# GLA score section moved ahead of the rotary blocks, with its temporaries, the retention scores and one drained projection assigned to other pool tags

A Trainium2 kernel in Tile, reviewed for correctness before it was run.

## The reference

~~~python
import jax, jax.numpy as jnp
from jax import lax
import numpy as np
D_MODEL = 1024
BATCH = 1
SEQ = 256
DEPTH = 2
CONV_DIM = 512
CONV_WIDTH = 3
RET_HEADS = 4
RET_HEAD_DIM = 128
RET_DIM = RET_HEADS * RET_HEAD_DIM
GLA_HEADS = 4
GLA_KEY_HEAD_DIM = 64
GLA_VAL_HEAD_DIM = 128
GLA_KEY_DIM = GLA_HEADS * GLA_KEY_HEAD_DIM
GLA_VAL_DIM = GLA_HEADS * GLA_VAL_HEAD_DIM
GLA_GATE_RANK = 16
GLA_GATE_TAU = 16.0
N_BRANCHES = 3
CHUNK = 64
D_FF = (((8 * D_MODEL + 2) // 3 + 255) // 256) * 256
ROPE_BASE = 10000.0
EPS = 1e-6
IN_COLS = 3 * CONV_DIM + 4 * RET_DIM + 2 * GLA_KEY_DIM + 2 * GLA_VAL_DIM + GLA_GATE_RANK + N_BRANCHES * D_MODEL
kernel_name = "hybrid_conv_retention_gla_gated_block"
def rms_norm(x, w):
    xf = x.astype(jnp.float32)
    y = xf * lax.rsqrt(jnp.mean(xf * xf, axis=-1, keepdims=True) + EPS)
    return (y * w.astype(jnp.float32)).astype(x.dtype)
def head_norm(y, w, center):
    b, t, h, d = y.shape
    if center:
        y = y - jnp.mean(y, axis=-1, keepdims=True)
    y = y * lax.rsqrt(jnp.mean(y * y, axis=-1, keepdims=True) + EPS)
    return y.reshape(b, t, h * d) * w.astype(jnp.float32)
def rotary(x, positions):
    half = x.shape[-1] // 2
    inv_freq = ROPE_BASE ** (-jnp.arange(half, dtype=jnp.float32) / half)
    ang = positions.astype(jnp.float32)[..., None] * inv_freq
    cos = jnp.cos(ang)[:, :, None, :]
    sin = jnp.sin(ang)[:, :, None, :]
    x1, x2 = x[..., :half], x[..., half:]
    return jnp.concatenate([x1 * cos - x2 * sin, x2 * cos + x1 * sin], axis=-1)
def to_chunks(x):
    b, t, h, d = x.shape
    return x.reshape(b, t // CHUNK, CHUNK, h, d).transpose(1, 0, 3, 2, 4)
def from_chunks(x):
    nc, b, h, c, d = x.shape
    return x.transpose(1, 0, 3, 2, 4).reshape(b, nc * c, h, d)
def short_conv(u, b_gate, c_gate, conv_w):
    z = c_gate * u
    t = z.shape[1]
    zp = jnp.pad(z, ((0, 0), (CONV_WIDTH - 1, 0), (0, 0)))
    y = sum(conv_w[i] * zp[:, i:i + t, :] for i in range(CONV_WIDTH))
    return b_gate * y
def retention(q, k, v):
    b, t, h, dk = q.shape
    dv = v.shape[-1]
    log_g = jnp.log(1.0 - 2.0 ** (-5.0 - jnp.arange(h, dtype=jnp.float32)))
    idx = jnp.arange(CHUNK, dtype=jnp.float32)
    diff = idx[:, None] - idx[None, :]
    causal = diff >= 0
    decay_mask = jnp.where(causal, jnp.exp(log_g[:, None, None] * jnp.maximum(diff, 0.0)), 0.0)
    q_decay = jnp.exp(log_g[:, None] * (idx + 1.0))[None, :, :, None]
    k_decay = jnp.exp(log_g[:, None] * (CHUNK - 1.0 - idx))[None, :, :, None]
    chunk_decay = jnp.exp(log_g * CHUNK)[None, :, None, None]
    q = q * (dk ** -0.5)
    def step(state, inp):
        qi, ki, vi = inp
        s = jnp.einsum('bhid,bhjd->bhij', qi, ki) * decay_mask
        intra = jnp.einsum('bhij,bhjv->bhiv', s, vi)
        inter = jnp.einsum('bhid,bhdv->bhiv', qi * q_decay, state)
        new_state = state * chunk_decay + jnp.einsum('bhjd,bhjv->bhdv', ki * k_decay, vi)
        return new_state, intra + inter
    state0 = jnp.zeros((b, h, dk, dv), jnp.float32)
    _, out = lax.scan(step, state0, (to_chunks(q), to_chunks(k), to_chunks(v)))
    return from_chunks(out)
def gated_linear_attention(q, k, v, log_a):
    b, t, h, dk = q.shape
    dv = v.shape[-1]
    q = q * (dk ** -0.5)
    tril = jnp.tril(jnp.ones((CHUNK, CHUNK), dtype=bool))[None, None, :, :, None]
    def step(state, inp):
        qi, ki, vi, gi = inp
        cum = jnp.cumsum(gi, axis=2)
        rel = cum[:, :, :, None, :] - cum[:, :, None, :, :]
        pair_decay = jnp.where(tril, jnp.exp(jnp.where(tril, rel, 0.0)), 0.0)
        s = jnp.einsum('bhid,bhjd,bhijd->bhij', qi, ki, pair_decay)
        intra = jnp.einsum('bhij,bhjv->bhiv', s, vi)
        inter = jnp.einsum('bhid,bhdv->bhiv', qi * jnp.exp(cum), state)
        last = cum[:, :, -1:, :]
        new_state = state * jnp.exp(last)[:, :, 0, :, None] + jnp.einsum(
            'bhjd,bhjv->bhdv', ki * jnp.exp(last - cum), vi)
        return new_state, intra + inter
    state0 = jnp.zeros((b, h, dk, dv), jnp.float32)
    _, out = lax.scan(step, state0, (to_chunks(q), to_chunks(k), to_chunks(v), to_chunks(log_a)))
    return from_chunks(out)
def split_columns(proj):
    sizes = ([CONV_DIM] * 3 + [RET_DIM] * 4
             + [GLA_KEY_DIM, GLA_KEY_DIM, GLA_VAL_DIM, GLA_VAL_DIM, GLA_GATE_RANK]
             + [D_MODEL] * N_BRANCHES)
    offsets = [int(o) for o in np.cumsum(sizes)[:-1]]
    return jnp.split(proj, offsets, axis=-1)
def mixer_block(h, positions, w_in, conv_w, ret_gn_w, gla_w_a2, gla_b_a, gla_gn_w,
                w_branch_a, w_branch_b, w_branch_c, w_out):
    bsz, t, _ = h.shape
    proj = (h @ w_in).astype(jnp.float32)
    (cu, cb, cc, rq, rk, rv, rg, gq, gk, gv, gr, ga_down,
     gate_a, gate_b, gate_c) = split_columns(proj)
    y_a = short_conv(cu, cb, cc, conv_w.astype(jnp.float32))
    rq = rotary(rq.reshape(bsz, t, RET_HEADS, RET_HEAD_DIM), positions)
    rk = rotary(rk.reshape(bsz, t, RET_HEADS, RET_HEAD_DIM), positions)
    rv = rv.reshape(bsz, t, RET_HEADS, RET_HEAD_DIM)
    y_b = head_norm(retention(rq, rk, rv), ret_gn_w, center=True) * jax.nn.silu(rg)
    gate_logits = ga_down @ gla_w_a2.astype(jnp.float32) + gla_b_a.astype(jnp.float32)
    log_a = (jax.nn.log_sigmoid(gate_logits) / GLA_GATE_TAU).reshape(bsz, t, GLA_HEADS, GLA_KEY_HEAD_DIM)
    gq = gq.reshape(bsz, t, GLA_HEADS, GLA_KEY_HEAD_DIM)
    gk = gk.reshape(bsz, t, GLA_HEADS, GLA_KEY_HEAD_DIM)
    gv = gv.reshape(bsz, t, GLA_HEADS, GLA_VAL_HEAD_DIM)
    y_c = head_norm(gated_linear_attention(gq, gk, gv, log_a), gla_gn_w, center=False) * jax.nn.silu(gr)
    merged = (jax.nn.sigmoid(gate_a) * (y_a @ w_branch_a.astype(jnp.float32))
              + jax.nn.sigmoid(gate_b) * (y_b @ w_branch_b.astype(jnp.float32))
              + jax.nn.sigmoid(gate_c) * (y_c @ w_branch_c.astype(jnp.float32)))
    return (merged @ w_out.astype(jnp.float32)).astype(h.dtype)
def swiglu(h, w_gate, w_up, w_down):
    return (jax.nn.silu(h @ w_gate) * (h @ w_up)) @ w_down
def setup_inputs(seed: int = 0) -> dict:
    key = jax.random.key(seed)
    ks = jax.random.split(key, 20)
    f32 = jnp.float32
    def normal(k, shape, scale):
        return jax.random.normal(k, shape, f32) * scale
    def gain(k, shape):
        return 1.0 + 0.1 * jax.random.normal(k, shape, f32)
    return {
        "x": normal(ks[0], (BATCH, SEQ, D_MODEL), 1.0),
        "positions": jnp.broadcast_to(jnp.arange(SEQ, dtype=jnp.int32), (BATCH, SEQ)),
        "norm_mix_pre": gain(ks[1], (DEPTH, D_MODEL)),
        "w_in": normal(ks[2], (DEPTH, D_MODEL, IN_COLS), D_MODEL ** -0.5),
        "conv_w": normal(ks[3], (DEPTH, CONV_WIDTH, CONV_DIM), CONV_WIDTH ** -0.5),
        "ret_gn_w": gain(ks[4], (DEPTH, RET_DIM)),
        "gla_w_a2": normal(ks[5], (DEPTH, GLA_GATE_RANK, GLA_KEY_DIM), GLA_GATE_RANK ** -0.5),
        "gla_b_a": normal(ks[6], (DEPTH, GLA_KEY_DIM), 0.1),
        "gla_gn_w": gain(ks[7], (DEPTH, GLA_VAL_DIM)),
        "w_branch_a": normal(ks[8], (DEPTH, CONV_DIM, D_MODEL), CONV_DIM ** -0.5),
        "w_branch_b": normal(ks[9], (DEPTH, RET_DIM, D_MODEL), RET_DIM ** -0.5),
        "w_branch_c": normal(ks[10], (DEPTH, GLA_VAL_DIM, D_MODEL), GLA_VAL_DIM ** -0.5),
        "w_out": normal(ks[11], (DEPTH, D_MODEL, D_MODEL), D_MODEL ** -0.5),
        "norm_mix_post": gain(ks[12], (DEPTH, D_MODEL)),
        "norm_ffn_pre": gain(ks[13], (DEPTH, D_MODEL)),
        "w_ffn_gate": normal(ks[14], (DEPTH, D_MODEL, D_FF), D_MODEL ** -0.5),
        "w_ffn_up": normal(ks[15], (DEPTH, D_MODEL, D_FF), D_MODEL ** -0.5),
        "w_ffn_down": normal(ks[16], (DEPTH, D_FF, D_MODEL), D_FF ** -0.5),
        "norm_ffn_post": gain(ks[17], (DEPTH, D_MODEL)),
    }
def reference(x, positions, norm_mix_pre, w_in, conv_w, ret_gn_w, gla_w_a2, gla_b_a, gla_gn_w,
              w_branch_a, w_branch_b, w_branch_c, w_out, norm_mix_post, norm_ffn_pre,
              w_ffn_gate, w_ffn_up, w_ffn_down, norm_ffn_post):
    for layer in range(DEPTH):
        h = rms_norm(x, norm_mix_pre[layer])
        m = mixer_block(h, positions, w_in[layer], conv_w[layer], ret_gn_w[layer], gla_w_a2[layer],
                        gla_b_a[layer], gla_gn_w[layer], w_branch_a[layer], w_branch_b[layer],
                        w_branch_c[layer], w_out[layer])
        x = x + rms_norm(m, norm_mix_post[layer]).astype(x.dtype)
        h = rms_norm(x, norm_ffn_pre[layer])
        f = swiglu(h, w_ffn_gate[layer], w_ffn_up[layer], w_ffn_down[layer])
        x = x + rms_norm(f, norm_ffn_post[layer]).astype(x.dtype)
    return x
_drawn_inputs = setup_inputs
def setup_inputs(seed=0):
    import zlib
    import numpy as np
    out = dict(_drawn_inputs(seed))
    spreads = {}
    factors = {}
    for name, (base, spread) in spreads.items():
        noise = np.random.default_rng([zlib.crc32(name.encode()), seed]).standard_normal(out[name].shape)
        drawn = base * np.exp(spread * noise) if base else spread * noise
        out[name] = __import__('jax').numpy.asarray(drawn.astype(out[name].dtype))
    for name, factor in factors.items():
        out[name] = (out[name] * factor).astype(out[name].dtype)
    return out
~~~

## The kernel before

This version deadlocked:

~~~text
DeadlockException: Deadlock detected!
Tile cw_395_4090 (needed by I-4091, InstDMACopy from kernel.py::304) is waiting for a slot of tag 'cw' of pool 'p1' (bufs=1); all of that tag's slots are held by cw_27_256.
Tile nw_287_2599 (needed by I-2600, InstDMACopy from kernel.py::136) is waiting for a slot of tag 'nw' of pool 'p1' (bufs=2); all of that tag's slots are held by nw_254_2371, nw_25_251.
Tile S_130_933 (needed by I-934, InstTensorTensor from kernel.py::471) is waiting for a slot of tag 'S' of pool 'p1' (bufs=3); all of that tag's slots are held by S_102_825, S_126_919, S_78_731.
Tile gnw_530_5091 (needed by I-5092, InstDMACopy from kernel.py::297) is waiting for a slot of tag 'gnw' of pool 'p1' (bufs=1); all of that tag's slots are held by gnw_509_4875.
Tile long_158_1239 (needed by I-1240, InstActivation from kernel.py::309) is waiting for a slot of tag 'long' of pool 'p1' (bufs=6); all of that tag's slots are held by long_137_1023, long_138_1025, long_144_1117, long_146_1122, long_31_312, long_37_410.
Tile mm_174_1292 (needed by I-1299, InstMatmult from kernel.py::197) is waiting for a slot of tag 'mm' of pool 'ps' (bufs=3); all of that tag's slots are held by mm_156_1165, mm_157_1166, mm_173_1291.
Tile whi37_1306 (needed by I-1309, InstTensorCopy from kernel.py::91) is waiting for a slot of tag 'whi' of pool 'wp' (bufs=8); all of that tag's slots are held by whi29_1058, whi30_1076, whi31_1094, whi32_1112, whi33_1180, whi34_1198, whi35_1216, whi36_1234.
[cut]
~~~

~~~python
from contextlib import ExitStack
import numpy as np
import concourse.bass as bass
import concourse.tile as tile
from concourse import mybir
from concourse._compat import with_exitstack
F32 = mybir.dt.float32
F32R = mybir.dt.float32r
I32 = mybir.dt.int32
U8 = mybir.dt.uint8
AF = mybir.ActivationFunctionType
ALU = mybir.AluOpType
PSUM = bass.MemoryType.PSUM
P = 128
D = 1024
SEQ = 256
NT = SEQ // P
DEPTH = 2
HEADS = 4
D_FF = 2816
EPS = 1e-6
UW = 1024
XW = 4 * (SEQ + 2)
NSLOT = 8
NRAW = 4
W_AHEAD = 300
URGENT = 600
OFF = dict(cu=0, cb=512, cc=1024, rq=1536, rk=2048, rv=2560, rg=3072, gqk=3584,
           gv=4096, gr=4608, gate_a=5136, gate_b=6160, gate_c=7184)
INV_FREQ_BITS = [
    1065353216, 1063104471, 1061157137, 1059470816, 1058010522, 1056527311, 1054337179, 1052440602,
    1050798235, 1049376004, 1047712804, 1045579757, 1043732615, 1042133056, 1040747895, 1038909397,
    1036831949, 1035032952, 1033475086, 1032126029, 1030116803, 1028093503, 1026341397, 1024824136,
    1023510242, 1021334738, 1019364176, 1017657739, 1016180025, 1014779187, 1012562929, 1010643729,
    1008981770, 1007542573, 1005959600, 1003801108, 1001931932, 1000313292, 998911607, 997151245,
    995049015, 993228559, 991652109, 990286959, 988353832, 986306396, 984533390, 982998030,
    981668463, 979567074, 977573004, 975846211, 974350870, 973033389, 970790694, 968848599,
    967166815, 965710450, 964208660, 962024421, 960132947, 958494999, 957076594, 955395299]
TWO_PI = [6.25, 0.03271484375, 0.000469207763671875, 1.2516975402832031e-06, 3.958120942115784e-09,
          9.094947017729282e-12, 1.1510792319313623e-12]
C_ID, C_DD, C_DO, C_IF, C_M, C_LM, C_END = 0, 128, 640, 1152, 1216, 2368, 3264
def shape_constants():
    i = np.arange(P)
    diff = (i[None, :] - i[:, None]).astype(np.float64)
    c = np.zeros((P, C_END), np.float32)
    c[:, C_ID:C_DD] = np.eye(P)
    for h in range(HEADS):
        g = 1.0 - 2.0 ** (-5.0 - h)
        c[:, C_DD + h * P:C_DD + (h + 1) * P] = np.where(diff >= 0, P ** -0.5 * g ** np.maximum(diff, 0), 0.0)
        c[:, C_DO + h * P:C_DO + (h + 1) * P] = P ** -0.5 * g ** (P + diff)
    c[:, C_IF:C_M] = np.array(INV_FREQ_BITS, np.uint32).view(np.float32)[None, :]
    m = np.zeros((9, P, P))
    tp, t = i[:, None], i[None, :]
    m[0] = tp > t
    for l in range(7):
        b = 1 << l
        mid = (t // (2 * b)) * 2 * b + b
        m[1 + l] = np.where(t >= mid, (tp >= mid) & (tp <= t), (tp > t) & (tp < mid))
    m[8] = tp <= t
    c[:, C_M:C_LM] = (m / 16.0).transpose(1, 0, 2).reshape(P, 9 * P)
    for l in range(7):
        b = 1 << l
        same = (tp // (2 * b)) == (t // (2 * b))
        c[:, C_LM + l * P:C_LM + (l + 1) * P] = same & (tp % (2 * b) < b) & (t % (2 * b) >= b)
    return c
class Weights:
    def __init__(self, tc, raw_pool, pool):
        self.tc, self.nc, self.raw_pool, self.pool = tc, tc.nc, raw_pool, pool
        self.base = tc.cur_priority
        self.units, self.blocks, self.live, self.issued, self.next = [], [], {}, 0, 0
    def add(self, ap2d, r0, nk, c0, n):
        step = UW // n
        us = []
        for k in range(0, nk, step):
            us.append((len(self.units), k))
            self.units.append((ap2d, r0 + k * P, min(step, nk - k), c0, n))
        self.blocks.append(us)
    def issue(self):
        if self.issued == len(self.units):
            return
        u = self.issued
        w, r0, nk, c0, n = self.units[u]
        nc = self.nc
        with self.tc.high_priority(offset=min(W_AHEAD, max(self.tc.cur_priority - self.base, 0))):
            raw = self.raw_pool.tile([P, UW], F32, tag="raw", name=f"raw{u}")
            hi = self.pool.tile([P, UW], F32R, tag="whi", name=f"whi{u}")
            lo = self.pool.tile([P, UW], F32R, tag="wlo", name=f"wlo{u}")
            c = slice(0, nk * n)
            nc.sync.dma_start(out=raw[:, c].rearrange("p (k n) -> p k n", n=n),
                              in_=w[r0:r0 + nk * P, c0:c0 + n].rearrange("(k p) n -> p k n", p=P))
            nc.scalar.copy(hi[:, c], raw[:, c])
            nc.vector.tensor_tensor(lo[:, c], raw[:, c], hi[:, c].bitcast(F32), ALU.subtract)
        self.live[u] = (hi[:, c].rearrange("p (k n) -> p k n", n=n), lo[:, c].rearrange("p (k n) -> p k n", n=n), nk)
        self.issued += 1
    def take(self):
        us = self.blocks[self.next]
        self.next += 1
        return us
    def get(self, u):
        return self.live[u]
    def done(self, n=1):
        for _ in range(n):
            self.issue()
@with_exitstack
def trunk(ctx: ExitStack, tc: tile.TileContext, ins, out):
    nc = tc.nc
    V, A, G, T = nc.vector, nc.scalar, nc.gpsimd, nc.tensor
    const = ctx.enter_context(tc.tile_pool(name="const", bufs=1))
    raw_pool = ctx.enter_context(tc.tile_pool(name="rawp", bufs=NRAW))
    wpool = ctx.enter_context(tc.tile_pool(name="wp", bufs=NSLOT))
    p1 = ctx.enter_context(tc.tile_pool(name="p1", bufs=1))
    sm = ctx.enter_context(tc.tile_pool(name="sm", bufs=4))
    ps = ctx.enter_context(tc.tile_pool(name="ps", bufs=1, space=PSUM))
    cnt = [0]
    def nm(s):
        cnt[0] += 1
        return f"{s}_{cnt[0]}"
    def gt(cols=512, tag="gt", bufs=5, dt=F32):
        return p1.tile([P, cols], dt, tag=tag, name=nm(tag), bufs=bufs)
    def ut():
        return gt(512, "ut", 4)
    def bank(tag):
        return ps.tile([P, 512], F32, tag=tag, name=nm(tag), bufs={"mm": 3, "tp": 1, "ac": 4}[tag])
    def h4(ap):
        return ap.rearrange("p (h n) -> p h n", h=4)
    x_sb = [const.tile([P, D], F32, tag=f"x{t}", name=f"x{t}") for t in range(NT)]
    cst = const.tile([P, C_M], F32, tag="cst", name="cst")
    W = Weights(tc, raw_pool, wpool)
    ident = cst[:, C_ID:C_DD]
    with tc.high_priority():
        nc.sync.dma_start(out=x_sb[0], in_=ins["x"][0, 0:P, :])
        nc.sync.dma_start(out=ident, in_=ins["consts"][:, C_ID:C_DD])
    posi = const.tile([P, NT], I32, tag="posi", name="posi")
    def norm_w(name, l):
        w = p1.tile([P, D], F32, tag="nw", name=nm("nw"), bufs=2)
        nc.sync.dma_start(out=w, in_=ins[name][l].partition_broadcast(P))
        return w
    with tc.high_priority():
        w_mix_pre = norm_w("norm_mix_pre", 0)
    def load_rest():
        nc.sync.dma_start(out=x_sb[1], in_=ins["x"][0, P:2 * P, :])
        nc.sync.dma_start(out=posi, in_=ins["positions"][0].rearrange("(t p) -> p t", p=P))
        nc.sync.dma_start(out=cst[:, C_DD:], in_=ins["consts"][:, C_DD:C_M])
    for l in range(DEPTH):
        w_in = ins["w_in"][l]
        W.add(w_in, 0, 8, OFF["gqk"], 512)
        W.add(w_in, 0, 8, OFF["gr"], 256)
        W.add(w_in, 0, 8, OFF["gr"] + 256, 272)
        for nme in ("rq", "rk", "rv", "rg", "gv", "cc", "cu", "cb"):
            W.add(w_in, 0, 8, OFF[nme], 512)
        for br in "abc":
            for nb in range(2):
                W.add(w_in, 0, 8, OFF["gate_" + br] + nb * 512, 512)
            for nb in range(2):
                W.add(ins["w_branch_" + br][l], 0, 4, nb * 512, 512)
        for nb in range(2):
            W.add(ins["w_out"][l], 0, 8, nb * 512, 512)
        def down(f):
            n = min(512, D_FF - f * 512)
            for nb in range(2):
                W.add(ins["w_ffn_down"][l], f * 512, n // P, nb * 512, 512)
        for f in range(6):
            n = min(512, D_FF - f * 512)
            for wn in ("w_ffn_gate", "w_ffn_up"):
                W.add(ins[wn][l], 0, 8, f * 512, n)
            if 1 <= f:
                down(f - 1)
        down(5)
    for u in range(NSLOT):
        W.issue()
        if u == 1:
            load_rest()
    mlev = const.tile([P, 9, P], F32R, tag="mlev", name="mlev")
    lmask = const.tile([P, 7, P], U8, tag="lmask", name="lmask")
    mflat, lflat = mlev.rearrange("p l n -> p (l n)"), lmask.rearrange("p l n -> p (l n)")
    for i in range(2):
        mraw = raw_pool.tile([P, UW], F32, tag="raw", name=f"mraw{i}")
        nc.sync.dma_start(out=mraw, in_=ins["consts"][:, C_M + i * UW:C_M + (i + 1) * UW])
        if i == 0:
            G.tensor_copy(mflat[:, :UW], mraw)
        else:
            G.tensor_copy(mflat[:, UW:], mraw[:, :9 * P - UW])
            G.tensor_copy(lflat, mraw[:, 9 * P - UW:])
    one = const.tile([P, 1], F32, tag="one", name="one")
    G.memset(one, 1.0)
    mhalf = const.tile([P, 4], F32, tag="mhalf", name="mhalf")
    G.memset(mhalf, -0.5)
    gaT = []
    for t in range(NT):
        g = const.tile([17, P], F32, tag=f"gaT{t}", name=f"gaT{t}")
        G.memset(g, 1.0)
        gaT.append(g)
    def rsqrt(v, n=1):
        G.tensor_tensor(v, v, mhalf[:, :n], ALU.pow)
    def mm3(acc, lhs, k, whi, wlo, kw, first, last):
        hi, lo = lhs
        T.matmul(acc, hi[:, k, :], whi[:, kw, :], start=first, stop=False)
        T.matmul(acc, hi[:, k, :], wlo[:, kw, :], start=False, stop=False)
        T.matmul(acc, lo[:, k, :], whi[:, kw, :], start=False, stop=last)
    def run(acc, lhs, us, first=True, last=True, done=False):
        for i, (u, k0) in enumerate(us):
            whi, wlo, nk = W.get(u)
            for k in range(nk):
                mm3(acc, lhs, k0 + k, whi, wlo, k, first and k0 + k == 0,
                    last and i == len(us) - 1 and k == nk - 1)
            if done:
                W.done()
    def to_T(src, hi, lo, c0, n=4):
        tp = bank("tp")
        for c in range(n):
            T.transpose(tp[:, c * P:(c + 1) * P], src[:, c * P:(c + 1) * P], ident)
        ho = hi[:, c0:c0 + n, :].rearrange("p k n -> p (k n)")
        lo_ = lo[:, c0:c0 + n, :].rearrange("p k n -> p (k n)")
        A.copy(ho, tp[:, :n * P])
        V.tensor_tensor(lo_, tp[:, :n * P], ho.bitcast(F32), ALU.subtract)
    def pair(kt, tag, bufs):
        return (p1.tile([P, kt, P], F32R, tag=tag + "hi", name=nm(tag + "hi"), bufs=bufs),
                p1.tile([P, kt, P], F32R, tag=tag + "lo", name=nm(tag + "lo"), bufs=bufs))
    def pre_norm(t, w):
        xs = gt(XW, "xs", 2)[:, :D]
        hT = pair(8, f"hT{t}", 1)
        for c in range(2):
            cs = slice(c * 512, (c + 1) * 512)
            V.tensor_tensor(xs[:, cs], x_sb[t][:, cs], w[:, cs], ALU.mult)
            to_T(xs[:, cs], hT[0], hT[1], 4 * c)
        ss = sm.tile([P, 1], F32, tag="ss", name=nm("ss"))
        rs = sm.tile([P, 1], F32, tag="rs", name=nm("rs"))
        junk = gt(XW, "xs", 2)[:, :D]
        A.activation(junk, x_sb[t], AF.Square, scale=1.0 / 32.0, accum_out=ss)
        G.tensor_scalar(rs, ss, EPS, None, ALU.add)
        rsqrt(rs)
        return hT, rs
    def post_norm(t, banks, w, after=None):
        ss = sm.tile([P, 2], F32, tag="ss2", name=nm("ss2"))
        rs = sm.tile([P, 1], F32, tag="rs", name=nm("rs"))
        tmp = []
        for nb in range(2):
            c = slice(nb * 512, (nb + 1) * 512)
            o = ut()
            V.tensor_tensor(o, banks[nb], w[:, c], ALU.mult)
            tmp.append(o)
            junk = gt()
            A.activation(junk, banks[nb], AF.Square, scale=1.0 / 32.0, accum_out=ss[:, nb:nb + 1])
        G.tensor_scalar(rs, ss[:, 0:1], ss[:, 1:2], EPS, ALU.add, ALU.add)
        rsqrt(rs)
        for nb in range(2):
            c = slice(nb * 512, (nb + 1) * 512)
            V.scalar_tensor_tensor(x_sb[t][:, c], tmp[nb], rs, x_sb[t][:, c], ALU.mult, ALU.add)
            if after:
                after(c)
    def trig():
        n = NT * 64
        def tt():
            return gt(n)
        posf = sm.tile([P, NT], F32, tag="posf", name="posf")
        V.tensor_copy(posf, posi)
        r = tt()
        for t in range(NT):
            V.tensor_scalar(r[:, t * 64:(t + 1) * 64], cst[:, C_IF:C_M], posf[:, t:t + 1], None, ALU.mult)
        def rounded(src, mult, magic):
            o = tt()
            V.tensor_scalar(o, src, mult, None, ALU.mult)
            V.tensor_scalar(o, o, magic, None, ALU.add)
            V.tensor_scalar(o, o, magic, None, ALU.subtract)
            return o
        m0 = 12582912.0
        q = {}
        inv = float(np.float32(1.0 / (2.0 * np.pi)))
        full = rounded(r, inv, 2 * m0)
        q["h"] = rounded(full, 1.0, 4096 * m0)
        q["l"] = tt()
        V.tensor_tensor(q["l"], full, q["h"], ALU.subtract)
        for s in "h0 h1 h2 l0 h3 l1 Rm m0 m1 l2 m2 h4 l3 m3 h5 l4 h6 Rk k0 k1 k2 k3".split():
            if s[0] == "R":
                q[s[1]] = rounded(r, inv, m0)
            else:
                V.scalar_tensor_tensor(r, q[s[0]], -TWO_PI[int(s[1])], r, ALU.mult, ALU.add)
        lim = 3.1415925
        V.tensor_scalar(r, r, lim, -lim, ALU.min, ALU.max)
        c = tt()
        A.activation(c, r, AF.Abs)
        V.tensor_scalar(c, c, -1.0, float(np.float32(np.pi / 2)), ALU.mult, ALU.add)
        cos = const.tile([P, NT, 64], F32, tag="cos", name="cos")
        sin = const.tile([P, NT, 2, 64], F32, tag="sin", name="sin")
        A.activation(cos.rearrange("p t n -> p (t n)"), c, AF.Sin)
        A.activation(sin[:, :, 1, :], r.rearrange("p (t n) -> p t n", t=NT), AF.Sin)
        V.tensor_scalar(sin[:, :, 0, :], sin[:, :, 1, :], -1.0, None, ALU.mult)
        return cos, sin
    TS = range(NT)
    with tc.high_priority():
        hT, rstd = zip(*[pre_norm(t, w_mix_pre) for t in TS])
    cos, sin = trig()
    for l in range(DEPTH):
        w_post = norm_w("norm_mix_post", l)
        def gn_w(nme):
            w = p1.tile([P, 512], F32, tag="gnw", name=nm("gnw"))
            nc.sync.dma_start(out=w, in_=ins[nme][l].partition_broadcast(P))
            return w
        wa = p1.tile([17, 256], F32, tag="wa", name=nm("wa"))
        nc.sync.dma_start(out=wa[0:16, :], in_=ins["gla_w_a2"][l])
        nc.sync.dma_start(out=wa[16:17, :], in_=ins["gla_b_a"][l].rearrange("(o n) -> o n", o=1))
        cw = p1.tile([P, 4, 3], F32, tag="cw", name=nm("cw"))
        for i in range(3):
            nc.sync.dma_start(out=cw[:, :, i], in_=ins["conv_w"][l, i].rearrange("(c p) -> p c", p=P))
        def urgent():
            return tc.high_priority(offset=URGENT)
        def drain1(o, acc, t):
            with urgent():
                A.activation(o, acc, AF.Identity, scale=rstd[t])
        def block(width=512):
            us = W.take()
            accs = [bank("mm") for _ in TS]
            for i in range(len(us)):
                for t in TS:
                    run(accs[t][:, :width], hT[t], us[i:i + 1], last=i == len(us) - 1, done=t == 1)
            return accs
        us = [W.take() for _ in range(2)]
        gr_sb, qkT = [], []
        for t in TS:
            acc = bank("mm")
            run(acc, hT[t], us[0], done=t == 1)
            qk = ut()
            drain1(qk, acc, t)
            acc = bank("mm")
            run(acc[:, :256], hT[t], us[1], done=t == 1)
            g = gt(512, "long", 6)
            drain1(g[:, :256], acc[:, :256], t)
            gr_sb.append(g)
            tp = bank("tp")
            for c in range(4):
                T.transpose(tp[:, c * P:(c + 1) * P], qk[:, c * P:(c + 1) * P], ident)
            o = gt(512, "qkT", 6)
            A.activation(o[:, :256], tp[:, :256], AF.Copy, scale=0.125)
            A.copy(o[:, 256:], tp[:, 256:])
            qkT.append(h4(o))
        for t, acc in enumerate(block(272)):
            ga_sb = sm.tile([P, 16], F32, tag="ga", name=nm("ga"))
            drain1(ga_sb, acc[:, 256:272], t)
            drain1(gr_sb[t][:, 256:512], acc[:, :256], t)
            tp = bank("tp")
            T.transpose(tp[:16, :P], ga_sb, ident)
            A.copy(gaT[t][0:16, :], tp[:16, :P])
        gl = []
        table = None
        for t in TS:
            z = bank("ac")[:, :256]
            T.matmul(z, gaT[t], wa, start=True, stop=True)
            e = gt(256)
            i = A.activation(e, z, AF.Abs)
            if t == 0:
                with tc.issue_after(i.ins):
                    table = A.preload_act_table_set("natural_log_exp_and_others")
            with tc.issue_after(table.ins):
                A.activation(e, e, AF.Exp, scale=-1.0)
                A.activation(e, e, AF.Ln, bias=one)
            V.scalar_tensor_tensor(e, z, 0.0, e, ALU.min, ALU.subtract)
            ghi = gt(256, "ghi", 2, F32R)
            glo = gt(256, "glo", 2, F32R)
            A.copy(ghi, e)
            V.tensor_tensor(glo, e, ghi.bitcast(F32), ALU.subtract)
            gl.append((ghi, glo))
        def rotary_T(accs):
            outs = []
            for t in TS:
                x, a, b = ut(), gt(), gt()
                drain1(x, accs[t], t)
                x4 = x.rearrange("p (h s n) -> p h s n", h=4, s=2)
                a4 = a.rearrange("p (h s n) -> p h s n", h=4, s=2)
                b4 = b.rearrange("p (h s n) -> p h s n", h=4, s=2)
                V.tensor_tensor(a.rearrange("p (h n) -> p h n", h=8), x.rearrange("p (h n) -> p h n", h=8),
                                cos[:, t].unsqueeze(1).to_broadcast([P, 8, 64]), ALU.mult)
                for s in range(2):
                    V.tensor_tensor(b4[:, :, s, :], x4[:, :, 1 - s, :],
                                    sin[:, t, s].unsqueeze(1).to_broadcast([P, 4, 64]), ALU.mult)
                G.tensor_tensor(a, a, b, ALU.add)
                tp = bank("tp")
                for c in range(4):
                    T.transpose(tp[:, c * P:(c + 1) * P], a[:, c * P:(c + 1) * P], ident)
                o = gt(512, "qkT", 6)
                A.copy(o, tp)
                outs.append(h4(o))
            return outs
        rqT = rotary_T(block())
        rkT = rotary_T(block())
        S_gla = {}
        cross = {}
        def par(S, o):
            return S.rearrange("p (a b n) -> p a b n", a=2, b=2)[:, :, o, :]
        def scores(S, jobs):
            accs = [bank("ac") for _ in range(2)]
            for i, (kq, _) in enumerate(jobs):
                for a in range(2):
                    for o in range(2):
                        r = slice(64 * o, 64 * o + 64)
                        c = (2 * i + a) * P
                        T.matmul(accs[o][:, c:c + P], kq[0][a][r], kq[1][a][r], start=True, stop=True)
            for i, (_, m) in enumerate(jobs):
                for o in range(2):
                    src = accs[o][:, i * 256:(i + 1) * 256].rearrange("p (a n) -> p a n", a=2)
                    if m == "diag":
                        V.tensor_tensor(par(S, o), src, ident.unsqueeze(1).to_broadcast([P, 2, P]), ALU.mult)
                    elif m == "all":
                        A.copy(par(S, o), src)
                    else:
                        V.copy_predicated(par(S, o), lmask[:, m - 1, :].unsqueeze(1).to_broadcast([P, 2, P]), src)
        for t in TS:
            S = gt(512, "S", 3)
            S_gla[(t, t)] = S
            jobs = [(([qkT[t][:, 2 + a, :] for a in range(2)], [qkT[t][:, a, :] for a in range(2)]), "diag")]
            for half in ((1, 0) if t == 0 else (0, 1)):
                m0 = t + 4 * half
                qf, kf = [], []
                for pr in range(2):
                    acc = bank("ac")
                    rhs = mlev[:, m0:m0 + 4, :].rearrange("p l n -> p (l n)")
                    T.matmul(acc, gl[t][0][:, pr * P:(pr + 1) * P], rhs, start=True, stop=False)
                    T.matmul(acc, gl[t][1][:, pr * P:(pr + 1) * P], rhs, start=False, stop=True)
                    f = gt()
                    A.activation(f, acc, AF.Exp)
                    a = gt()
                    V.tensor_tensor(h4(a), h4(f), qkT[t][:, pr, :].unsqueeze(1).to_broadcast([P, 4, P]), ALU.mult)
                    V.tensor_tensor(h4(f), h4(f), qkT[t][:, 2 + pr, :].unsqueeze(1).to_broadcast([P, 4, P]),
                                    ALU.mult)
                    qf.append(h4(a))
                    kf.append(h4(f))
                for i in range(4):
                    m = m0 + i
                    if m in (0, 8):
                        src = kf if m == 0 else qf
                        c = gt(256, "ghi" if m == 0 else "glo", 2)
                        for pr in range(2):
                            G.tensor_copy(c[:, pr * P:(pr + 1) * P], src[pr][:, i, :])
                        cross[m] = [c[:, pr * P:(pr + 1) * P] for pr in range(2)]
                    else:
                        jobs.append((([kf[a][:, i, :] for a in range(2)], [qf[a][:, i, :] for a in range(2)]), m))
                while jobs:
                    scores(S, jobs[:2])
                    jobs = jobs[2:]
        S_gla[(0, 1)] = gt(512, "S", 3)
        scores(S_gla[(0, 1)], [((cross[0], cross[8]), "all")])
        def drain(accs):
            vs = []
            for t in TS:
                v = gt(512, "long", 6)
                drain1(v, accs[t], t)
                vs.append(h4(v))
            return vs
        def attend(S, v):
            outs = []
            for t in TS:
                acc = bank("ac")
                for h in range(4):
                    for j in range(t + 1):
                        T.matmul(acc[:, h * P:(h + 1) * P], h4(S[(j, t)])[:, h, :], v[j][:, h, :],
                                 start=(j == 0), stop=(j == t))
                outs.append(acc)
            return outs
        def gated(o, raw, w, f):
            s = ut()
            with urgent():
                A.activation(s, raw, AF.Sigmoid, scale=f)
                V.scalar_tensor_tensor(s, raw, f, s, ALU.mult, ALU.mult)
            G.tensor_tensor(o, s, w, ALU.mult)
        S_ret = {}
        for j, t in ((0, 0), (0, 1), (1, 1)):
            acc = bank("ac")
            for h in range(4):
                T.matmul(acc[:, h * P:(h + 1) * P], rkT[j][:, h, :], rqT[t][:, h, :], start=True, stop=True)
            S = gt(512, "S", 3)
            c = C_DD if j == t else C_DO
            V.tensor_tensor(S, acc, cst[:, c:c + 512], ALU.mult)
            S_ret[(j, t)] = S
        rv = drain(block())
        o_ret = attend(S_ret, rv)
        y_b = []
        w_gn = gn_w("ret_gn_w")
        for t, a in enumerate(block()):
            g = gt(512, "long", 6)
            gated(g, a, w_gn, rstd[t])
            y_b.append(g)
        for t in TS:
            st = sm.tile([P, 4, 6], F32, tag="st", name=nm("st"))
            mv = sm.tile([P, 4, 2], F32, tag="mv", name=nm("mv"))
            for h in range(4):
                V.bn_stats(st[:, h, :], o_ret[t][:, h * P:(h + 1) * P])
                V.bn_aggr(mv[:, h, :], st[:, h, :])
            rs = sm.tile([P, 4], F32, tag="rs4", name=nm("rs4"))
            G.tensor_scalar(rs, mv[:, :, 1], EPS, None, ALU.add)
            rsqrt(rs, 4)
            y = gt()
            for h in range(4):
                c = slice(h * P, (h + 1) * P)
                V.tensor_scalar(y[:, c], o_ret[t][:, c], mv[:, h, 0:1], rs[:, h:h + 1], ALU.subtract, ALU.mult)
            V.tensor_tensor(y_b[t], y, y_b[t], ALU.mult)
        gv = drain(block())
        o_gla = attend(S_gla, gv)
        y_c = []
        w_gn = gn_w("gla_gn_w")
        for t in TS:
            ss = sm.tile([P, 4], F32, tag="ss4", name=nm("ss4"))
            y = gt()
            for h in range(4):
                A.activation(y[:, h * P:(h + 1) * P], o_gla[t][:, h * P:(h + 1) * P], AF.Square,
                             scale=0.125, accum_out=ss[:, h:h + 1])
            rs = sm.tile([P, 4], F32, tag="rs4", name=nm("rs4"))
            G.tensor_scalar(rs, ss, 0.5, EPS, ALU.mult, ALU.add)
            rsqrt(rs, 4)
            y = gt()
            V.tensor_tensor(h4(y), h4(o_gla[t]), rs.unsqueeze(2).to_broadcast([P, 4, P]), ALU.mult)
            gated(gr_sb[t], gr_sb[t], w_gn, 1.0)
            V.tensor_tensor(gr_sb[t], gr_sb[t], y, ALU.mult)
            y_c.append(gr_sb[t])
        cc = drain(block())
        cu = block()
        zT = gt(XW, "xs", 2).rearrange("p (c n) -> p c n", c=4)
        G.memset(zT[:, :, 0:2], 0.0)
        for t in TS:
            z = ut()
            with urgent():
                V.scalar_tensor_tensor(z, cu[t], rstd[t], cc[t].rearrange("p h n -> p (h n)"), ALU.mult, ALU.mult)
            tp = bank("tp")
            for c in range(4):
                T.transpose(tp[:, c * P:(c + 1) * P], z[:, c * P:(c + 1) * P], ident)
            A.copy(zT[:, :, 2 + t * P:2 + (t + 1) * P], h4(tp))
        cb = block()
        yT_a = []
        for t in TS:
            b = ut()
            drain1(b, cb[t], t)
            tp = bank("tp")
            for c in range(4):
                T.transpose(tp[:, c * P:(c + 1) * P], b[:, c * P:(c + 1) * P], ident)
            y = gt()
            for c in range(4):
                yc = y[:, c * P:(c + 1) * P]
                V.tensor_scalar(yc, zT[:, c, t * P:t * P + P], cw[:, c, 0:1], None, ALU.mult)
                for i in (1, 2):
                    V.scalar_tensor_tensor(yc, zT[:, c, t * P + i:t * P + i + P], cw[:, c, i:i + 1], yc,
                                           ALU.mult, ALU.add)
            V.tensor_tensor(y, y, tp, ALU.mult)
            yT = pair(4, "yT", 4)
            hi = yT[0].rearrange("p k n -> p (k n)")
            A.copy(hi, y)
            V.tensor_tensor(yT[1].rearrange("p k n -> p (k n)"), y, hi.bitcast(F32), ALU.subtract)
            yT_a.append(yT)
        merged = [gt(XW, "xs", 2)[:, :D] for _ in TS]
        mT = [None, None]
        for br in range(3):
            if br == 0:
                yT = yT_a
            else:
                yT = []
                for t in TS:
                    yT.append(pair(4, "yT", 4))
                    to_T((y_b, y_c)[br - 1][t], yT[t][0], yT[t][1], 0)
            sig = {}
            for nb in range(2):
                accs = block()
                for t in TS:
                    s = ut()
                    with urgent():
                        A.activation(s, accs[t], AF.Sigmoid, scale=rstd[t])
                    sig[(nb, t)] = s
            us = [W.take(), W.take()]
            def merge(nb, t, acc):
                c = slice(nb * 512, (nb + 1) * 512)
                s = sig[(nb, t)]
                if br == 0:
                    V.tensor_tensor(merged[t][:, c], s, acc, ALU.mult)
                else:
                    V.tensor_tensor(s, s, acc, ALU.mult)
                    (G if br == 1 else V).tensor_tensor(merged[t][:, c], merged[t][:, c], s, ALU.add)
            order = [(nb, t) for nb in range(2) for t in TS] if br < 2 else [(nb, t) for t in TS for nb in range(2)]
            for nb, t in order:
                acc = bank("mm")
                run(acc, yT[t], us[nb], done=t == 1)
                with urgent():
                    merge(nb, t, acc)
                if br == 2:
                    if nb == 0:
                        mT[t] = pair(8, f"hT{t}", 1)
                    to_T(merged[t][:, nb * 512:(nb + 1) * 512], mT[t][0], mT[t][1], 4 * nb)
        w_ffn_pre = norm_w("norm_ffn_pre", l)
        us = [W.take() for _ in range(2)]
        nxt = []
        for t in TS:
            banks = [bank("ac") for _ in range(2)]
            for nb in range(2):
                run(banks[nb], mT[t], us[nb], done=t == 1)
            with tc.high_priority():
                post_norm(t, banks, w_post)
                nxt.append(pre_norm(t, w_ffn_pre))
        hT, rstd = zip(*nxt)
        w_post = norm_w("norm_ffn_post", l)
        if l + 1 < DEPTH:
            w_mix_pre = norm_w("norm_mix_pre", l + 1)
        acc_d = None
        aT = {}
        def act(t, g, u, n):
            s = ut()
            with urgent():
                A.activation(s[:, :n], g[:, :n], AF.Silu, scale=rstd[t])
                V.scalar_tensor_tensor(s[:, :n], u[:, :n], rstd[t], s[:, :n], ALU.mult, ALU.mult)
            yT = pair(4, "yT", 4)
            to_T(s, yT[0], yT[1], 0, n // P)
            return yT
        for f in range(6):
            n = min(512, D_FF - f * 512)
            if f == 0:
                us = [W.take() for _ in range(2)]
                for t in TS:
                    pr = []
                    for b in range(2):
                        acc = bank("mm")
                        run(acc[:, :n], hT[t], us[b], done=t == 1)
                        pr.append(acc)
                    aT[(f, t)] = act(t, pr[0], pr[1], n)
            else:
                gs = block(n)
                ups = block(n)
                for t in TS:
                    aT[(f, t)] = act(t, gs[t], ups[t], n)
            if f == 0:
                continue
            if f == 1:
                acc_d = [[bank("ac") for _ in range(2)] for _ in TS]
            if f < 5:
                us = [W.take(), W.take()]
                for nb in range(2):
                    for t in TS:
                        run(acc_d[t][nb], aT[(f - 1, t)], us[nb], f == 1, False, done=t == 1)
        us = [W.take() for _ in range(4)]
        nxt = []
        for t in TS:
            for nb in range(2):
                for f in (4, 5):
                    run(acc_d[t][nb], aT[(f, t)], us[2 * (f - 4) + nb], False, f == 5, done=t == 1)
            with tc.high_priority():
                if l + 1 < DEPTH:
                    post_norm(t, acc_d[t], w_post)
                    nxt.append(pre_norm(t, w_mix_pre))
                else:
                    post_norm(t, acc_d[t], w_post,
                              lambda c: nc.sync.dma_start(out=out[0, t * P:(t + 1) * P, c], in_=x_sb[t][:, c]))
        if nxt:
            hT, rstd = zip(*nxt)
_INS = ["x", "positions", "norm_mix_pre", "w_in", "conv_w", "ret_gn_w", "gla_w_a2", "gla_b_a", "gla_gn_w",
        "w_branch_a", "w_branch_b", "w_branch_c", "w_out", "norm_mix_post", "norm_ffn_pre", "w_ffn_gate",
        "w_ffn_up", "w_ffn_down", "norm_ffn_post"]
def kernel(**inputs):
    import concourse.bacc as _bacc
    from concourse.bass_utils import run_bass_kernel_spmd as _run
    nc = _bacc.Bacc("TRN2", target_bir_lowering=False, num_devices=1)
    arrays, args = {}, {}
    named = [(n, np.ascontiguousarray(inputs[n])) for n in _INS] + [("consts", shape_constants())]
    for name, a in named:
        arrays[f"in_{name}_dram"] = a
        args[name] = nc.dram_tensor(f"in_{name}_dram", a.shape, mybir.dt.from_np(a.dtype), kind="ExternalInput").ap()
    out = nc.dram_tensor("out_0_dram", (1, SEQ, D), F32, kind="ExternalOutput").ap()
    with tile.TileContext(nc, schedule_with_timeline_sim=True) as tc:
        trunk(tc, args, out)
    r = _run(nc, [arrays], core_ids=[0])
    return r.results[0]["out_0_dram"]
~~~

## The change

The change is meant to remove the slot deadlock by keeping the retention score tiles out of tag `S`, whose three slots hold the GLA scores until `attend(S_gla, gv)`. The retention scores go into the two wide `xs` buffers, which are idle at that point. GLA scoring now runs right after the gate log-decays, and its `f`/`a` temporaries borrow the `yThi`/`yTlo` buffers that are not needed until the branch stage. The `cc` projection is drained into `ut` instead of `long`, and the SBUF footprint stays the same.

~~~diff
--- before.py
+++ after.py
@@ -358,8 +358,64 @@
             glo = gt(256, "glo", 2, F32R)
             A.copy(ghi, e)
             V.tensor_tensor(glo, e, ghi.bitcast(F32), ALU.subtract)
             gl.append((ghi, glo))
+        S_gla = {}
+        cross = {}
+        def par(S, o):
+            return S.rearrange("p (a b n) -> p a b n", a=2, b=2)[:, :, o, :]
+        def scores(S, jobs):
+            accs = [bank("ac") for _ in range(2)]
+            for i, (kq, _) in enumerate(jobs):
+                for a in range(2):
+                    for o in range(2):
+                        r = slice(64 * o, 64 * o + 64)
+                        c = (2 * i + a) * P
+                        T.matmul(accs[o][:, c:c + P], kq[0][a][r], kq[1][a][r], start=True, stop=True)
+            for i, (_, m) in enumerate(jobs):
+                for o in range(2):
+                    src = accs[o][:, i * 256:(i + 1) * 256].rearrange("p (a n) -> p a n", a=2)
+                    if m == "diag":
+                        V.tensor_tensor(par(S, o), src, ident.unsqueeze(1).to_broadcast([P, 2, P]), ALU.mult)
+                    elif m == "all":
+                        A.copy(par(S, o), src)
+                    else:
+                        V.copy_predicated(par(S, o), lmask[:, m - 1, :].unsqueeze(1).to_broadcast([P, 2, P]), src)
+        for t in TS:
+            S = gt(512, "S", 3)
+            S_gla[(t, t)] = S
+            jobs = [(([qkT[t][:, 2 + a, :] for a in range(2)], [qkT[t][:, a, :] for a in range(2)]), "diag")]
+            for half in ((1, 0) if t == 0 else (0, 1)):
+                m0 = t + 4 * half
+                qf, kf = [], []
+                for pr in range(2):
+                    acc = bank("ac")
+                    rhs = mlev[:, m0:m0 + 4, :].rearrange("p l n -> p (l n)")
+                    T.matmul(acc, gl[t][0][:, pr * P:(pr + 1) * P], rhs, start=True, stop=False)
+                    T.matmul(acc, gl[t][1][:, pr * P:(pr + 1) * P], rhs, start=False, stop=True)
+                    f = gt(512, "yThi", 4)
+                    A.activation(f, acc, AF.Exp)
+                    a = gt(512, "yTlo", 4)
+                    V.tensor_tensor(h4(a), h4(f), qkT[t][:, pr, :].unsqueeze(1).to_broadcast([P, 4, P]), ALU.mult)
+                    V.tensor_tensor(h4(f), h4(f), qkT[t][:, 2 + pr, :].unsqueeze(1).to_broadcast([P, 4, P]),
+                                    ALU.mult)
+                    qf.append(h4(a))
+                    kf.append(h4(f))
+                for i in range(4):
+                    m = m0 + i
+                    if m in (0, 8):
+                        src = kf if m == 0 else qf
+                        c = gt(256, "ghi" if m == 0 else "glo", 2)
+                        for pr in range(2):
+                            G.tensor_copy(c[:, pr * P:(pr + 1) * P], src[pr][:, i, :])
+                        cross[m] = [c[:, pr * P:(pr + 1) * P] for pr in range(2)]
+                    else:
+                        jobs.append((([kf[a][:, i, :] for a in range(2)], [qf[a][:, i, :] for a in range(2)]), m))
+                while jobs:
+                    scores(S, jobs[:2])
+                    jobs = jobs[2:]
+        S_gla[(0, 1)] = gt(512, "S", 3)
+        scores(S_gla[(0, 1)], [((cross[0], cross[8]), "all")])
         def rotary_T(accs):
             outs = []
             for t in TS:
                 x, a, b = ut(), gt(), gt()
@@ -381,68 +437,12 @@
                 outs.append(h4(o))
             return outs
         rqT = rotary_T(block())
         rkT = rotary_T(block())
-        S_gla = {}
-        cross = {}
-        def par(S, o):
-            return S.rearrange("p (a b n) -> p a b n", a=2, b=2)[:, :, o, :]
-        def scores(S, jobs):
-            accs = [bank("ac") for _ in range(2)]
-            for i, (kq, _) in enumerate(jobs):
-                for a in range(2):
-                    for o in range(2):
-                        r = slice(64 * o, 64 * o + 64)
-                        c = (2 * i + a) * P
-                        T.matmul(accs[o][:, c:c + P], kq[0][a][r], kq[1][a][r], start=True, stop=True)
-            for i, (_, m) in enumerate(jobs):
-                for o in range(2):
-                    src = accs[o][:, i * 256:(i + 1) * 256].rearrange("p (a n) -> p a n", a=2)
-                    if m == "diag":
-                        V.tensor_tensor(par(S, o), src, ident.unsqueeze(1).to_broadcast([P, 2, P]), ALU.mult)
-                    elif m == "all":
-                        A.copy(par(S, o), src)
-                    else:
-                        V.copy_predicated(par(S, o), lmask[:, m - 1, :].unsqueeze(1).to_broadcast([P, 2, P]), src)
-        for t in TS:
-            S = gt(512, "S", 3)
-            S_gla[(t, t)] = S
-            jobs = [(([qkT[t][:, 2 + a, :] for a in range(2)], [qkT[t][:, a, :] for a in range(2)]), "diag")]
-            for half in ((1, 0) if t == 0 else (0, 1)):
-                m0 = t + 4 * half
-                qf, kf = [], []
-                for pr in range(2):
-                    acc = bank("ac")
-                    rhs = mlev[:, m0:m0 + 4, :].rearrange("p l n -> p (l n)")
-                    T.matmul(acc, gl[t][0][:, pr * P:(pr + 1) * P], rhs, start=True, stop=False)
-                    T.matmul(acc, gl[t][1][:, pr * P:(pr + 1) * P], rhs, start=False, stop=True)
-                    f = gt()
-                    A.activation(f, acc, AF.Exp)
-                    a = gt()
-                    V.tensor_tensor(h4(a), h4(f), qkT[t][:, pr, :].unsqueeze(1).to_broadcast([P, 4, P]), ALU.mult)
-                    V.tensor_tensor(h4(f), h4(f), qkT[t][:, 2 + pr, :].unsqueeze(1).to_broadcast([P, 4, P]),
-                                    ALU.mult)
-                    qf.append(h4(a))
-                    kf.append(h4(f))
-                for i in range(4):
-                    m = m0 + i
-                    if m in (0, 8):
-                        src = kf if m == 0 else qf
-                        c = gt(256, "ghi" if m == 0 else "glo", 2)
-                        for pr in range(2):
-                            G.tensor_copy(c[:, pr * P:(pr + 1) * P], src[pr][:, i, :])
-                        cross[m] = [c[:, pr * P:(pr + 1) * P] for pr in range(2)]
-                    else:
-                        jobs.append((([kf[a][:, i, :] for a in range(2)], [qf[a][:, i, :] for a in range(2)]), m))
-                while jobs:
-                    scores(S, jobs[:2])
-                    jobs = jobs[2:]
-        S_gla[(0, 1)] = gt(512, "S", 3)
-        scores(S_gla[(0, 1)], [((cross[0], cross[8]), "all")])
-        def drain(accs):
+        def drain(accs, tag="long", bufs=6):
             vs = []
             for t in TS:
-                v = gt(512, "long", 6)
+                v = gt(512, tag, bufs)
                 drain1(v, accs[t], t)
                 vs.append(h4(v))
             return vs
         def attend(S, v):
@@ -461,13 +461,14 @@
                 A.activation(s, raw, AF.Sigmoid, scale=f)
                 V.scalar_tensor_tensor(s, raw, f, s, ALU.mult, ALU.mult)
             G.tensor_tensor(o, s, w, ALU.mult)
         S_ret = {}
+        pair_S = [gt(XW, "xs", 2) for _ in TS]
         for j, t in ((0, 0), (0, 1), (1, 1)):
             acc = bank("ac")
             for h in range(4):
                 T.matmul(acc[:, h * P:(h + 1) * P], rkT[j][:, h, :], rqT[t][:, h, :], start=True, stop=True)
-            S = gt(512, "S", 3)
+            S = pair_S[j][:, t * 512:(t + 1) * 512]
             c = C_DD if j == t else C_DO
             V.tensor_tensor(S, acc, cst[:, c:c + 512], ALU.mult)
             S_ret[(j, t)] = S
         rv = drain(block())
@@ -509,9 +510,9 @@
             V.tensor_tensor(h4(y), h4(o_gla[t]), rs.unsqueeze(2).to_broadcast([P, 4, P]), ALU.mult)
             gated(gr_sb[t], gr_sb[t], w_gn, 1.0)
             V.tensor_tensor(gr_sb[t], gr_sb[t], y, ALU.mult)
             y_c.append(gr_sb[t])
-        cc = drain(block())
+        cc = drain(block(), "ut", 4)
         cu = block()
         zT = gt(XW, "xs", 2).rearrange("p (c n) -> p c n", c=4)
         G.memset(zT[:, :, 0:2], 0.0)
         for t in TS:
~~~

## The check

The check is the build for the chip, then a run in the instruction-level simulator with its race detector on. The run must end, and the outputs must be finite and agree with the reference within bounds. The ways it can end:

A. it passes
B. a data race: two accesses to the same memory (SBUF, PSUM or DRAM) that nothing orders, a PSUM bank conflict among them
C. a semaphore race: a wait that different increments can meet, or an increment or clear that is not ordered with a wait and can change what the wait sees
D. deadlock or hang: instructions wait on each other for ever, whether the build finds the cycle, the simulator stops, or the run times out
E. NaN or inf turns up in an output or on the way
F. wrong values: finite, but they differ from the reference by more than the check allows
G. a read of memory that was never written or still holds another tile's data, or an access out of bounds
H. the build refuses the kernel: no space, an operand or instruction that the hardware rules do not allow, or a check of the builder such as low-precision accumulation
I. the chip stops the program with an error

## The review, before the run

**Old cycle.** Three GLA tiles filled tag `S` and stayed live until `o_gla = attend(S_gla, gv)`. Three retention tiles asked for the same three slots earlier in the code. Now only GLA uses `S`: (0,0), (1,1) and (0,1) make 3 of 3, all dead before layer 1 writes its first.

**Slot counts in code order.** If each first write finds a slot freed by earlier code, reordering cannot deadlock, because each tag is served in code order.
- `xs` (2): the `pre_norm` tiles are dead, then the two `pair_S` tiles, dead after `attend(S_ret, rv)`. Next come `zT`, dead after the conv loop, the two `merged` tiles, dead after `to_T`, and then `pre_norm` again. The peak is 2.
- `yThi`/`yTlo` (4): GLA holds two of each per half, and `while jobs` consumes them before the next half. Later `yT_a` plus branch b make 4, and `aT[f-1]` plus `aT[f]` make 4.
- `ut` (4): `cc0`, `cc1` and `z0` make 3, and everything is dead before the four `sig` tiles.
- `long` (6): `gr_sb` 2, `rv` 2 and `y_b` 2. `gv` takes the slots of the dead `rv`.
- `qkT` (6): two GLA tiles, now dead early, plus four rotary tiles.
- `ghi`/`glo` (2): `cross[0]` is written in the last half of t=0, after the last read of `gl[0][0]`. `cross[8]` is written in the last half of t=1.
- `gt` (5) is less loaded than before. `nw`, `gnw` and `rs` follow the old order and fit.
- `ac` (4): a `scores` call holds 2, `o_ret` 2, `o_gla` 2 and `acc_d` 4, each group dead before the next.

**Least trusted place.** In the FFN, `gs = block(n)` then `ups = block(n)` want four `mm` banks out of three. The last bank, `ups[1]`, must wait for `gs[0]`, which `act(0)` frees once `ups[0]` is finished. `ups[0]` needs only its own weight units. Four gate units plus four up units fit the eight `whi` slots, and the units before them are already consumed. So the `ups[0]` matmuls and `act(0)` can overtake the blocked `ups[1]` matmul. The old report shows such overtaking: I-934 was stuck on a slot while weight splits and projections with far higher numbers had gone ahead. This resolves.

**Weights.** The moved section takes no weight block, so `W.take()` still meets rq, rk, rv, rg, gv, cc, cu, cb in order. `w_out` and FFN f=0 keep exactly 8 units resident, and `done` falls only on t==1.

**Reads and layouts.** `pair_S[j][:, t * 512:(t + 1) * 512]` reaches column 1024 of 1032. The first half of `pair_S[1]` is never written, and `attend` never reads it, since t=0 uses only j=0. `f` and `a` are fully written before use. The yT tags mix an F32 512-column tile with an F32R 4×128 tile, both 2048 bytes. `cc` keeps its `h4` view.

**PSUM.** In `scores` the two 64-row halves write separate banks, `accs[0]` and `accs[1]`. In `attend` each head's accumulation finishes before the next start flag, so the bank-wide clear in the Trainium skill's "PSUM — Partial Sum Buffer" does no harm. Same-bank reads by two engines in `post_norm` are ordered by Tile.

**Space.** No tag grew. By my sum SBUF needs about 205 KiB per partition against roughly 208 usable ("SBUF — State Buffer" in the Trainium skill), and PSUM is 3+1+4 = 8 banks. This is tight but fits.

**Numerics.** The level masks telescope to the sum over j+1..i. The exponents are sums of log-sigmoids, so `Exp` gives at most 1. The cross tile pairs m=0 keys with m=8 queries. Arithmetic is unchanged by the move.

Chances: A 0.81, B 0.02, C 0.01, D 0.08, E 0.01, F 0.03, G 0.01, H 0.02, I 0.01.

Forecast: A

## The result

The version passed the check.

## Why

**The deadlock that came before.** In the old code, tag `S` is created six times per layer: once per trip of the GLA loop, once for `S_gla[(0, 1)]`, then three times for retention. The report lists S_78, S_102 and S_126 as holders and S_130 as the waiter. Counted in that order, the holders are the three GLA tiles and the waiter is the first retention tile, later in the code.

The holders are last read by `attend(S_gla, gv)`, later still. That call could not overtake. Its `ac` tiles follow those of `attend(S_ret, rv)`, which need the retention scores.

A second route closes the same way. In code order, tag `long` gets two `gr_sb`, two `rv`, two `y_b`, then `gv`. The report shows six holders and a seventh tile, long_158, waiting. The `rv` tiles are freed only by `attend(S_ret, rv)`.

**What breaks it.** `S = pair_S[j][:, t * 512:(t + 1) * 512]` takes retention out of `S`, so its three slots serve the three GLA tiles alone. Leaving `gt(512, "S", 3)` there while moving GLA earlier would keep the same holders and waiter (by counting, not run).

**`xs`, two slots.** The mixer's `pre_norm` tiles end, in code order, before the layer begins. `pair_S` ends with `attend(S_ret, rv)`, `zT` with the convolution, and `merged` with `to_T`. Every reuse waits on accesses earlier in the code. Columns `t * 512` keep (0,0) and (0,1) apart in `pair_S[0]`. Without the `t` offset, (0,1) would overwrite (0,0) before `attend` reads it and give wrong values (not run).

**`yThi`/`yTlo`, four slots each.** A GLA half takes two of each, `while jobs` reads them, and the branch stage comes much later. Both users of a slot need 2048 bytes per partition.

**`ghi`/`glo`, two slots each.** With `((1, 0) if t == 0 else (0, 1))`, m=0 falls in the last half of t=0 and m=8 in the last half of t=1. Each cross tile is therefore written after the last read of the gate pair it can replace.

**`ut`, four slots.** `cc` takes two and `z` two, and `cc[0]` is already free after the first `z`.

**FFN `mm` banks.** `gs` and `ups` ask for four banks of three. `ups[1]` waits for `gs[0]`, which is released later in the code by the Silu line. That line reads only `g` and `rstd[t]`, so it needs no `ups` bank. The `ups[1]` matmuls hold weight units while they wait, but four gate and four up units fit the eight slots. This code is unchanged, and the pass is the first run shown that gets through it.

**Values.** The moved section calls no `W.take()`, so the weight blocks still match. Its inputs `qkT` and `gl` are complete before it, and the arithmetic is the same.

**Not settled.** The edits were run only together. By counting, `cc` could have stayed in `long`, since `gv` is dead by then. Whether the `yThi`/`yTlo` borrowing or the earlier placement was needed is not run.

## On a chip

The pass does not show how close the chip's `Exp`, `Ln`, `Sin` and `Silu` come to the simulator's values. By the Trainium skill's "ScalarE: Activation LUTs" they are table fits with error budgets, and a function missing from the active table set gives wrong numbers with no fault, though the compiler back end normally places a load before each activation that needs one. How those loads fall beside the explicit `preload_act_table_set` call is not shown. No chip run is shown.

## The review in hindsight

The forecast was right. The step that decided it was counting each tag in code order under one rule: a first write is safe if its slot is freed by earlier code. It applied this to `xs`, `yThi`, `ut`, `long` and `ghi` rather than only to the tag `S` that the edit set out to fix.

It also singled out the one place where the rule fails, the four `mm` banks in the FFN, and worked it through instead of trusting it.

There is one real flaw in that step. It says `gs[0]` is freed by `act(0)` "once `ups[0]` is finished". The Silu line reads only `g[:, :n]` and `rstd[t]`, and `u` is read by the next instruction. So `gs[0]` is free as soon as its own matmuls and the Silu are done. The review assumed a longer dependency than the code has. The conclusion survives, and the wait is safer than it described.

The review says the old `S` tiles held their slots until `attend(S_gla, gv)`, but not why that call could not simply run early. The `ac` tag order and the `long` slots, both readable in the old code, supply that.

## What to carry to other kernels

When a tile is moved to another tag to break a slot deadlock, list every user of the receiving tag in code order with its last access, and check that each new tile's slot is freed by earlier code. Where a slot is freed only by later code, find the exact instruction that frees it and list what that instruction itself needs, operand by operand. Moving code earlier does not help if the same tiles still hold the same slots until the same late reader, so find that reader first.
